# A change to a kernel

A Trainium2 kernel in Tile for eight cores. Each change is traced through the code before it is run; then its result is given, and at the end why.

## The inputs

From the reference program:

~~~python
D_MODEL = 2048
BATCH = 1
SEQ = 512
DEPTH = 1
GMLP_WIDTH = 1024
GMLP_GROUPS = 8
GMLP_GROUP_DIM = GMLP_WIDTH // GMLP_GROUPS
CHUNK = 128
ATTN_HEADS = 8
HEAD_DIM = 128
ATTN_WIDTH = ATTN_HEADS * HEAD_DIM
Q_LORA_RANK = 512
IDX_HEADS = 16
IDX_HEAD_DIM = 64
IDX_ROPE_DIM = 32
INDEX_TOPK = 256
QUERY_BLOCK = 128
ROPE_THETA = 10000.0
FFN_HIDDEN = -(-8 * D_MODEL // (3 * 256)) * 256
N_MOD = 6
NORM_EPS = 1e-6
COL_UV = 0
COL_QLAT = COL_UV + 2 * GMLP_WIDTH
COL_K = COL_QLAT + Q_LORA_RANK
COL_V = COL_K + ATTN_WIDTH
COL_KIDX = COL_V + ATTN_WIDTH
COL_IDXW = COL_KIDX + IDX_HEAD_DIM
COL_GATE = COL_IDXW + IDX_HEADS
IN_COLS = COL_GATE + 2 * D_MODEL
kernel_name = "hybrid_gmlp_dsa_gated_block"
_drawn_inputs = setup_float32
def setup_float32(seed: int = 0) -> dict:
    key = jax.random.key(0)
    ks = iter(jax.random.split(key, 32))
    f32 = jnp.float32
    def nrm(shape, scale):
        return jax.random.normal(next(ks), shape, f32) * scale
    def gain(shape):
        return 1.0 + 0.1 * jax.random.normal(next(ks), shape, f32)
    L = DEPTH
    return {
        "x": nrm((BATCH, SEQ, D_MODEL), 1.0),
        "c": nrm((BATCH, D_MODEL), 1.0),
        "w_mod": nrm((L, D_MODEL, N_MOD * D_MODEL), 0.5 * D_MODEL ** -0.5),
        "b_mod": nrm((L, N_MOD * D_MODEL), 0.01),
        "g_pre_mix": gain((L, D_MODEL)),
        "g_post_mix": gain((L, D_MODEL)),
        "w_in": nrm((L, D_MODEL, IN_COLS), D_MODEL ** -0.5),
        "gmlp_ln_g": gain((L, GMLP_WIDTH)),
        "gmlp_ln_b": nrm((L, GMLP_WIDTH), 0.02),
        "gmlp_w_s": nrm((L, GMLP_GROUPS, CHUNK, CHUNK), CHUNK ** -0.5),
        "gmlp_b_s": gain((L, GMLP_GROUPS, CHUNK)),
        "q_lat_norm_g": gain((L, Q_LORA_RANK)),
        "w_q_up": nrm((L, Q_LORA_RANK, ATTN_WIDTH), Q_LORA_RANK ** -0.5),
        "w_qidx_up": nrm((L, Q_LORA_RANK, IDX_HEADS * IDX_HEAD_DIM), Q_LORA_RANK ** -0.5),
        "kidx_ln_g": gain((L, IDX_HEAD_DIM)),
        "kidx_ln_b": nrm((L, IDX_HEAD_DIM), 0.02),
        "w_proj_a": nrm((L, GMLP_WIDTH, D_MODEL), GMLP_WIDTH ** -0.5),
        "w_proj_b": nrm((L, ATTN_WIDTH, D_MODEL), ATTN_WIDTH ** -0.5),
        "w_out": nrm((L, D_MODEL, D_MODEL), D_MODEL ** -0.5),
        "g_pre_ffn": gain((L, D_MODEL)),
        "g_post_ffn": gain((L, D_MODEL)),
        "w_ffn_gate": nrm((L, D_MODEL, FFN_HIDDEN), D_MODEL ** -0.5),
        "w_ffn_up": nrm((L, D_MODEL, FFN_HIDDEN), D_MODEL ** -0.5),
        "w_ffn_down": nrm((L, FFN_HIDDEN, D_MODEL), FFN_HIDDEN ** -0.5),
    }
def setup_float32(seed=0):
    import zlib
    import numpy as np
    out = dict(_drawn_inputs(seed))
    spreads = {}
    factors = {'b_mod': 3.15,
     'gmlp_ln_b': 21.95,
     'q_lat_norm_g': 2.831,
     'kidx_ln_g': 3.442,
     'kidx_ln_b': 8.0,
     'gmlp_ln_g': 2.705}
    for name, (base, spread) in spreads.items():
        noise = np.random.default_rng([zlib.crc32(name.encode()), seed]).standard_normal(out[name].shape)
        drawn = base * np.exp(spread * noise) if base else spread * noise
        out[name] = __import__('jax').numpy.asarray(drawn.astype(out[name].dtype))
    for name, factor in factors.items():
        out[name] = (out[name] * factor).astype(out[name].dtype)
    return out
def setup_inputs():
    return {k: jnp.asarray(v).astype(jnp.bfloat16) for k, v in setup_float32(0).items()}
~~~

## The kernel

This version passes the check below. Parts that the changes do not touch are left out, as marked.

~~~python
import numpy as np
import ml_dtypes
import concourse.bass as bass
import concourse.tile as tile
from concourse import mybir
from concourse.kernels.custom_comms.mesh import tile_mesh_einops_device
BF = mybir.dt.bfloat16
F32 = mybir.dt.float32
I32 = mybir.dt.int32
ALU = mybir.AluOpType
ACTF = mybir.ActivationFunctionType
G8 = [list(range(8))]
E8 = ("core_a", "core_b", "hbm")
NEG = -1e30
EPS = 1e-6
def input_shard_spec():
    return {
        "g_pre_mix": (None, E8),
        "g_post_mix": (None, E8),
        "g_pre_ffn": (None, E8),
        "g_post_ffn": (None, E8),
        "gmlp_ln_g": (None, E8),
# ... lines 23 to 33 left out
def _consts():
    bf = ml_dtypes.bfloat16
    c = {}
    perm = np.zeros((128, 128), np.float32)
    for d in range(64):
        perm[d + 64, d] = -1.0
        perm[d, d + 64] = 1.0
    s = np.arange(128)
    triu = (s[:, None] <= s[None, :]).astype(np.float32)
    cau = np.where(s[None, :] <= s[:, None], 0.0, NEG)
    grp8 = (s[:, None] // 8 == s[None, :] // 8).astype(np.float32)
    grp64 = (s[:, None] % 64 == s[None, :] % 64).astype(np.float32)
    c["cbf"] = np.concatenate([np.eye(128), grp8, grp64, perm, triu, cau], 1).astype(np.float32).astype(bf)
    inv = 1.0 / (10000.0 ** (np.arange(0, 128, 2, dtype=np.float32) / np.float32(128)))
    ang = np.arange(512, dtype=np.float32)[:, None] * inv[None, :].astype(np.float32)
    cos, sin = np.cos(ang).astype(np.float32), np.sin(ang).astype(np.float32)
    c["cs"] = np.concatenate([cos.T, cos.T, ], 0).astype(np.float32)
    c["cs"] = np.concatenate([c["cs"], np.concatenate([sin.T, sin.T], 0)], 1).astype(bf)
    inv = 1.0 / (10000.0 ** (np.arange(0, 32, 2, dtype=np.float32) / np.float32(32)))
    ang = np.arange(512, dtype=np.float32)[:, None] * inv[None, :].astype(np.float32)
    cos, sin = np.cos(ang).astype(np.float32), np.sin(ang).astype(np.float32)
    rope = np.concatenate([cos, cos, -sin, sin], 1)
    q = np.arange(512)
    cb = np.where(q[None, :] <= q[:, None], 0.0, NEG).astype(np.float32)
    pc = np.zeros((8, 128, 320), np.float32)
    for r in range(8):
        for t in range(4):
            tok = t * 128 + r * 16 + np.arange(16)
            for h in range(2):
                p = h * 64 + t * 16 + np.arange(16)
                pc[r, p, 0:64] = rope[tok]
                pc[r, p, 64:320] = cb[tok][:, h * 256:(h + 1) * 256]
    c["pc"] = pc
    return c
def kernel(tc, ins, outs):
    nc = tc.nc
    pid = nc.sync.partition_id()
    pidg = nc.gpsimd.partition_id()
    pidv = nc.vector.partition_id()
    cst = {k: nc.inline_tensor(v, name="cst_" + k) for k, v in _consts().items()}
    with tc.sbuf_pool(name="sb", bufs=1) as sb, tc.psum_pool(name="psp", bufs=8) as psp:
        with tc.manual_schedule(engines={mybir.EngineType.PE}):
            _body(tc, ins, outs, sb, psp, pid, pidg, pidv, cst)
def _body(tc, ins, outs, sb, psp, pid, pidg, pidv, cst):
    nc = tc.nc
    PE, ACT, DVE, POOL, SP = nc.tensor, nc.scalar, nc.vector, nc.gpsimd, nc.sync
    out = outs[0]
    AX = mybir.AxisListType.X
    def T(shape, dt, name, tag=None, bufs=None):
        kw = {}
        if tag:
            kw["tag"] = tag
        if bufs:
            kw["bufs"] = bufs
        return sb.tile(shape, dt, name=name, **kw)
    cnt = [0]
    def ps(shape=(128, 512), dt=F32):
        cnt[0] += 1
        return psp.tile(list(shape), dt, name=f"ps{cnt[0]}", tag="ps")
    def uq(p):
        cnt[0] += 1
        return f"{p}{cnt[0]}"
    wl = []
    def wdma(o, i, depth=4):
        ins_ = SP.dma_start(out=o, in_=i)
        if len(wl) >= depth:
            tc.add_manual_dep(
                ins_.ins, wl[-depth].ins.name,
                mybir.DependencyInfo(mybir.DependencyClass.Sync, mybir.DependencyReason.DATA),
                reason="pace",
            )
        wl.append(ins_)
    def xchg(o, i, stream, **kw):
        tile_mesh_einops_device(tc, o, i, replica_groups=G8, stream=stream, **kw)
    def mm(o, l, r, a, b):
        PE.matmul(o, l, r, start=a, stop=b)
    fillers = []
    debt = [0.0]
    def fill(us):
        us += debt[0]
        while us > 0 and fillers:
            try:
                us -= next(fillers[0])
            except StopIteration:
                fillers.pop(0)
        debt[0] = us if fillers else 0.0
    def drain(gen):
        for _ in gen:
            pass
    def fill_until(gen):
        while gen in fillers:
            g = fillers[0]
            drain(g)
            fillers.pop(0)
    def dep(later, earlier):
        tc.add_manual_dep(later.ins, earlier.ins.name,
                          mybir.DependencyInfo(mybir.DependencyClass.Sync, mybir.DependencyReason.DATA), reason="order")
    def act_table(name, after=()):
        p = ACT.preload_act_table_set(name)
        for a in after:
            dep(p, a)
        return p
    act_table("natural_log_exp_and_others")
    epsT = T([128, 1], F32, "epsT")
    DVE.memset(epsT[:], EPS)
    nhalf = T([128, 4], F32, "nhalf")
    DVE.memset(nhalf[:], -0.5)
    ones = T([128, 1], BF, "ones")
    DVE.memset(ones[:], 1.0)
    lb1 = T([2, 128], BF, "lb1")
    DVE.memset(lb1[:], 1.0)
    xts = []
    for t in range(4):
        xt = T([128, 2048], BF, f"xt{t}", "x4", 6)
        wdma(xt[:], ins["x"][0, t * 128:(t + 1) * 128, :])
        xts.append(xt)
        if t == 0:
            cbf = T([128, 768], BF, "cbf")
            SP.dma_start(out=cbf[:], in_=cst["cbf"][:])
    ident, _, _, perm, triu, cau = (cbf[:, i * 128:(i + 1) * 128] for i in range(6))
    prow = T([41, 128], BF, "prow")
    POOL.dma_start(out=prow[24:40, :], in_=ins["c"][0, :].rearrange("(k p) -> k p", p=128))
    for h in range(2):
        POOL.dma_start(
            out=prow[h:12:2, :],
            in_=ins["b_mod"][0, :].rearrange("(q r h p) -> h r q p", q=6, r=8, p=128)[h, bass.ds(pidg, 1)].squeeze(0),
        )
    for i, nm in enumerate(["g_pre_mix", "g_post_mix", "g_pre_ffn", "g_post_ffn"]):
# ... lines 162 to 171 left out
    for ch in range(4):
        for q in range(2):
            wdma(wm_m[:, ch * 4:ch * 4 + 4, q, :], wmv[:, ch * 4:ch * 4 + 4, q, bass.ds(pid, 1), :].squeeze(2))
    win = ins["w_in"][0].rearrange("(k p) c -> p k c", p=128)
    def load_cols(dst, base, width, mult, nch, dyn=True):
        step = 16 // nch
        for ch in range(nch):
            sl = slice(ch * step, (ch + 1) * step)
            src = win[:, sl, bass.ds(pid * mult + base, width)] if dyn else win[:, sl, base:base + width]
            wdma(dst[:, sl, :], src)
    wql = T([128, 16, 512], BF, "wql", "big", 4)
# ... lines 183 to 185 left out
    pc = T([128, 320], F32, "pc")
    wdma(pc[:], cst["pc"][:][bass.ds(pid, 1)].squeeze(0))
    ropei, cb = pc[:, 0:64], pc[:, 64:320]
    cf = T([128, 384], F32, "cf")
# ... lines 190 to 209 left out
    def load_mod(w_, qi, q):
        for ch in range(4):
            wdma(w_[:, ch * 4:ch * 4 + 4, qi, :], wmv[:, ch * 4:ch * 4 + 4, q, bass.ds(pid, 1), :].squeeze(2))
    load_mod(wm_r[0], 0, 2)
    load_mod(wm_r[0], 1, 3)
    wm_r.append(T([128, 16, 2, 256], BF, "wm_r1", "big", 4))
    load_mod(wm_r[1], 0, 4)
    load_mod(wm_r[1], 1, 5)
    xown = T([128, 4, 256], BF, "xown")
    wdma(xown[:], ins["x"][0].rearrange("(t r i) (s c) -> r (i s) t c", r=8, i=16, s=8)[bass.ds(pid, 1)].squeeze(0))
    wpab = T([128, 2, 8, 256], BF, "wpab", "w8b", 1)
    wpa, wpb = wpab[:, 0], wpab[:, 1]
# ... lines 222 to 231 left out
    POOL.dma_start(out=rw1[1:2, :], in_=ins["gmlp_b_s"][0])
    POOL.dma_start(out=lb1[0:1, :], in_=ins["gmlp_ln_b"][0:1, :])
    def rstd_act(dst, src, mul, P=128):
        l_ = T([P, 1], F32, uq("ln"), "ln", 4)
        ACT.activation(l_[:], src, ACTF.Ln, bias=epsT[0:P], scale=mul)
        return ACT.activation(dst, l_[:], ACTF.Exp, scale=-0.5)
    def rstd_pool(dst, src, n, mul, P=128):
        v_ = T([P, n], F32, uq("rv"), "rv", 4)
        DVE.tensor_scalar(out=v_[:], in0=src, scalar1=mul, scalar2=EPS, op0=ALU.mult, op1=ALU.add)
        POOL.tensor_tensor(out=dst, in0=v_[:], in1=nhalf[0:P, 0:n], op=ALU.pow)
    hT = T([128, 16, 512], BF, "hT", "h16", 1)
    ss = T([128, 4, 2], F32, "ss")
    prm = T([128, 41], F32, "prm")
    cT = T([128, 16], BF, "cT")
    SPL = 1024
    for t in range(4):
        xt = xts[t]
        jk = T([128, SPL], BF, uq("jk"), "t2k", 5)
        jk2 = T([128, 1024], BF, uq("jk2"), "t2k", 5)
        ACT.activation(jk[:], xt[:, 0:SPL], ACTF.Square, accum_out=ss[:, t, 0:1])
        DVE.tensor_tensor_reduce(out=jk2[:, 0:2048 - SPL], in0=xt[:, SPL:2048], in1=xt[:, SPL:2048], scale=1.0, scalar=0.0, op0=ALU.mult, op1=ALU.add, accum_out=ss[:, t, 1:2])
        s1 = T([128, 1], F32, uq("s1"), "s1", 2)
        DVE.tensor_tensor(out=s1[:], in0=ss[:, t, 0:1], in1=ss[:, t, 1:2], op=ALU.add)
        rs = T([128, 1], F32, uq("rs"), "rs", 2)
        xr_last = rstd_act(rs[:], s1[:], 1.0 / 2048)
        DVE.tensor_scalar(out=xt[:], in0=xt[:], scalar1=rs[:], scalar2=None, op0=ALU.mult)
        for hf in range(2):
            tp = ps((128, 8, 128), BF)
            for j in range(8):
                PE.transpose(tp[:, j, :], xt[:, (hf * 8 + j) * 128:(hf * 8 + j + 1) * 128], ident)
            dst = hT[:, hf * 8:hf * 8 + 8, t * 128:(t + 1) * 128]
            if hf == 0:
                ACT.copy(out=dst, in_=tp[:])
            else:
                DVE.tensor_copy(out=dst, in_=tp[:])
    pps = ps((128, 42), BF)
    PE.transpose(pps[:, 0:41], prow[:], ident[0:41, 0:41])
    DVE.tensor_copy(out=prm[:], in_=pps[:, 0:41])
    DVE.tensor_copy(out=cT[:], in_=pps[:, 24:40])
    def mod_cols(w_, dst):
        for q in range(2):
            for h in range(2):
                for k in range(16):
                    mm(dst[:, q * 2 + h:q * 2 + h + 1], w_[:, k, q, h * 128:(h + 1) * 128], cT[:, k:k + 1], k == 0, k == 15)
    mps = ps((128, 4))
    mod_cols(wm_m, mps)
    mraw = T([128, 4], F32, "mraw")
    msrc = T([128, 4], F32, "msrc")
    DVE.tensor_tensor(out=mraw[:], in0=mps[:], in1=prm[:, 0:4], op=ALU.add)
    DVE.scalar_tensor_tensor(out=msrc[:, 0:2], in0=mraw[:, 2:4], scalar=1.0, in1=prm[:, 12:14], op0=ALU.add, op1=ALU.mult)
    DVE.tensor_copy(out=msrc[:, 2:4], in_=mraw[:, 0:2])
    mall = T([128, 8, 4], F32, "mall")
    xchg(mall[:], msrc[:], "A", repeat="R p f -> S p R f")
    hor = T([128, 16, 64], BF, "hor", "t2k", 5)
    for hf in range(2):
        js = slice(hf * 8, hf * 8 + 8)
        DVE.tensor_copy(
            out=hor[:, js, :].rearrange("p j (t i) -> p j t i", t=4),
            in_=hT[:, js, :].rearrange("p j (t r i) -> p j t r i", r=8, i=16)[:, :, :, bass.ds(pidv, 1), :].squeeze(3),
        )
    ho = T([128, 16, 64], BF, "ho", "t2k", 5)
    def ab1(j):
        return mall[:, j // 2, j % 2:j % 2 + 1], mall[:, j // 2, 2 + j % 2:3 + j % 2]
    for j in range(16):
        a, b = ab1(j)
        DVE.tensor_scalar(out=ho[:, j, :], in0=hor[:, j, :], scalar1=a, scalar2=b, op0=ALU.mult, op1=ALU.add)
    for j in range(16):
        a, b = ab1(j)
        if 9 <= j < 13:
            ACT.activation(hT[:, j, :], hT[:, j, :], ACTF.Identity, bias=b, scale=a)
        else:
            (POOL if j >= 13 else DVE).tensor_scalar(out=hT[:, j, :], in0=hT[:, j, :], scalar1=a, scalar2=b, op0=ALU.mult, op1=ALU.add)
    tg = T([128, 4, 512], BF, "tg")
    gact = []
    tbl_n = []
    def gates(pair):
        pss = [ps(), ps()]
        for k in range(16):
            for m in range(2):
                c0 = pair * 256 + m * 128
                mm(pss[m][:], wg[:, k, c0:c0 + 128], hT[:, k, :], k == 0, k == 15)
            yield 0.53
        for m in range(2):
            if pair == 0:
                i_ = ACT.activation(tg[:, m, :], pss[m][:], ACTF.Tanh, scale=0.5)
                dep(i_, tbl_g)
                gact.append(i_)
            else:
                e = T([128, 512], F32, uq("ge"), "t2k", 5)
                dep(ACT.activation(e[:], pss[m][:], ACTF.Exp, scale=-1.0), tbl_n[0])
                POOL.tensor_scalar(out=e[:], in0=e[:], scalar1=1e30, scalar2=1.0, op0=ALU.min, op1=ALU.add)
                with nc.allow_low_precision("gate"):
                    DVE.reciprocal(tg[:, 2 + m, :], e[:])
    vg = T([128, 4, 128], F32, "vg")
    va = T([128, 4, 128], BF, "va")
    vst = T([128, 4, 6], F32, "vst")
    vsG = T([128, 8, 24], F32, "vsG")
    def f_v():
        for t in range(4):
            vp = ps((128, 256))
            for k in range(16):
                mm(vp[:], hT[:, k, t * 128:(t + 1) * 128], wuv[:, k, 2:4, :].rearrange("p a b -> p (a b)"), k == 0, k == 15)
                if k % 4 == 3:
                    yield 0.53
            gact.append(ACT.activation(vg[:, t, :], vp[:, 0:128], ACTF.Gelu_apprx_tanh))
            ACT.copy(out=va[:, t, :], in_=vp[:, 128:256])
            DVE.bn_stats(vst[:, t, :], vg[:, t, :])
        xchg(vsG[:], vst[:].rearrange("p a b -> p (a b)"), "A", repeat="R p f -> S p R f")
    uT = T([128, 512], BF, "uT")
    def f_u():
        up = ps()
        for k in range(16):
            mm(up[:], wuv[:, k, 0, :], hT[:, k, :], k == 0, k == 15)
            if k % 2:
                yield 0.53
        gact.append(ACT.activation(uT[:], up[:], ACTF.Gelu_apprx_tanh))
        tbl_n.append(act_table("natural_log_exp_and_others", gact))
    wsT = T([128, 128], BF, "wsT")
    Rsv = T([128, 128], F32, "Rsv")
    def f_sp0():
        wsp = ps((128, 128), BF)
        PE.transpose(wsp[:], wsr[:], ident)
        DVE.tensor_tensor(out=wsT[:], in0=wsp[:], in1=triu, op=ALU.mult)
        yield 0.1
    def f_sp1():
        rp = ps((1, 128))
        mm(rp[:], ones[:], wsT[:], True, True)
        ACT.copy(out=rw1[0:1, :], in_=rp[:])
        yield 0.1
    def f_sp2():
        rp2 = ps((128, 128))
        mm(rp2[:], lb1[:], rw1[:], True, True)
        ACT.copy(out=Rsv[:], in_=rp2[:])
        yield 0.1
# ... lines 366 to 369 left out
    def rope_a(src, nm):
        xb = T([128, 512], BF, uq("xb"), "t1k", 9)
        ACT.copy(out=xb[:], in_=src[:])
        t1 = T([128, 512], F32, uq("t1"), "t2k", 5)
        POOL.tensor_tensor(out=t1[:], in0=xb[:], in1=cosT, op=ALU.mult)
        rope_s[nm] = (xb, t1)
    def rope_b(dst, nm):
        xb, t1 = rope_s[nm]
        rp = ps()
        mm(rp[:], perm, xb[:], True, True)
        t2 = T([128, 512], F32, uq("t2"), "t2k", 5)
        DVE.tensor_tensor(out=t2[:], in0=rp[:], in1=sinT, op=ALU.mult)
        POOL.tensor_tensor(out=dst[:], in0=t1[:], in1=t2[:], op=ALU.add)
    def f_k():
        kp = ps()
        for k in range(16):
            mm(kp[:], wuv[:, k, 1, :], hT[:, k, :], k == 0, k == 15)
            if k % 2:
                yield 0.53
        rope_a(kp, "k")
    def f_q():
        qp2 = ps()
        qlv = qlG[:].rearrange("p r (k t i) -> p k t r i", k=4, i=16)
        for k in range(4):
            mm(qp2[:].rearrange("p (t r i) -> p t r i", r=8, i=16), wq[:, k, :], qlv[:, k], k == 0, k == 3)
        rope_a(qp2, "q")
        yield 1.05
    def f_rk():
        rope_b(kT, "k")
        yield 0.26
    def f_rq():
        rope_b(qT, "q")
        yield 0.26
    m2raw = T([128, 8], F32, "m2raw")
    m2s = T([128, 8], F32, "m2s")
# ... lines 405 to 407 left out
    ab2 = T([128, 2, 2, 8], F32, "ab2")
    def f_mod(g):
        mp = ps((128, 4))
        mod_cols(wm_r[g], mp)
        DVE.tensor_tensor(out=m2raw[:, g * 4:g * 4 + 4], in0=mp[:], in1=prm[:, 4 + 4 * g:8 + 4 * g], op=ALU.add)
        yield 1.3
        if g == 1:
            POOL.tensor_tensor(out=m2s[:, 0:2], in0=m2raw[:, 0:2], in1=prm[:, 14:16], op=ALU.mult)
            DVE.scalar_tensor_tensor(out=m2s[:, 2:4], in0=m2raw[:, 4:6], scalar=1.0, in1=prm[:, 16:18], op0=ALU.add, op1=ALU.mult)
            POOL.tensor_copy(out=m2s[:, 4:6], in_=m2raw[:, 2:4])
            POOL.tensor_tensor(out=m2s[:, 6:8], in0=m2raw[:, 6:8], in1=prm[:, 18:20], op=ALU.mult)
            xchg(m2G[:], m2s[:], "A", repeat="R p f -> S p R f")
            POOL.tensor_copy(out=ab2[:, 0], in_=m2G[:, :, 2:4].rearrange("p s h -> p h s"))
            POOL.tensor_copy(out=ab2[:, 1], in_=m2G[:, :, 4:6].rearrange("p s h -> p h s"))
    def f_W():
        for dst, c0 in ((Wm, 0), (Wf, 6)):
            wp = ps((128, 256))
            for h in range(2):
                lb = T([128, 16, 8], F32, uq("lb"), "lb", 2)
                POOL.tensor_copy(out=lb[:], in_=m2G[:, :, c0 + h].unsqueeze(1).to_broadcast([128, 16, 8]))
                mm(wp[:, h * 128:(h + 1) * 128], lb[:].rearrange("p a b -> p (a b)"), identf, True, True)
            ACT.copy(out=dst[:], in_=wp[:])
        yield 0.8
    yaG = {}
    def f_sv():
        vmv = T([128, 4, 2], F32, "vmv")
        for t in range(4):
            DVE.bn_aggr(vmv[:, t, :], vsG[:, :, t * 6:t * 6 + 6])
        vrs = T([128, 4], F32, "vrs")
        rstd_pool(vrs[:], vmv[:, :, 1], 4, 1.0)
        vln = T([128, 4, 128], BF, "vln", "t1k", 9)
        for t in range(4):
            DVE.tensor_scalar(out=vln[:, t, :], in0=vg[:, t, :], scalar1=vmv[:, t, 0:1], scalar2=vrs[:, t:t + 1], op0=ALU.subtract, op1=ALU.mult)
        svp = ps()
        for c in range(4):
            mm(svp[:, c * 128:(c + 1) * 128], vln[:, c, :], wsT[:], True, True)
        sv = T([128, 512], F32, "sv", "t2k", 5)
        DVE.scalar_tensor_tensor(
            out=sv[:].rearrange("p (c t) -> p c t", c=4), in0=svp[:].rearrange("p (c t) -> p c t", c=4), scalar=prm[:, 40:41],
            in1=Rsv[:].unsqueeze(1).to_broadcast([128, 4, 128]), op0=ALU.mult, op1=ALU.add)
        ya = T([128, 512], BF, "ya", "t1k", 9)
        POOL.tensor_tensor(out=ya[:], in0=sv[:], in1=uT[:], op=ALU.mult)
        yaG["t"] = T([128, 8, 512], BF, "yaG", "y8", 2)
        xchg(yaG["t"][:], ya[:], "A", repeat="R p f -> S p R f")
        yield 0.4
    pa = T([128, 2, 512], BF, "pa")
    def f_pa():
        for m in range(2):
            pp_ = ps()
            for k in range(8):
                mm(pp_[:], wpa[:, k, m * 128:(m + 1) * 128], yaG["t"][:, k, :], k == 0, k == 7)
                if k % 2:
                    yield 0.53
            DVE.scalar_tensor_tensor(out=pa[:, m, :], in0=tg[:, m, :], scalar=1.0, in1=pp_[:], op0=ALU.add, op1=ALU.mult)
    tbl_g = act_table("gelu_apprx_tanh_and_others", [xr_last])
    g_sv, g_q, g_rq = f_sv(), f_q(), f_rq()
    fillers.extend([gates(0), f_v(), f_sp0(), f_u(), f_sp1(), f_k(), f_sp2(), g_q, f_rk(), g_sv, g_rq, gates(1), f_mod(0), f_mod(1), f_pa()])
    qps = ps((128, 256))
    for k in range(16):
        for h in range(2):
            mm(qps[h * 64:h * 64 + 64, :], ho[:, k, :], wql[:, k, h * 256:(h + 1) * 256], k == 0, k == 15)
    kps = ps((128, 80))
    for k in range(16):
        for h in range(2):
            mm(kps[h * 64:h * 64 + 64, :], ho[:, k, :], wki[:, k, :], k == 0, k == 15)
    jq = T([128, 256], BF, "jq", "t1k", 9)
    sq = T([128, 1], F32, "sq")
    ACT.activation(jq[:], qps[:], ACTF.Square, accum_out=sq[:])
    sqp = ps((128, 1))
    mm(sqp[:], grp64, sq[:], True, True)
    rq = T([128, 1], F32, "rq")
    rstd_pool(rq[:], sqp[:], 1, 1.0 / 512)
    qn = T([128, 256], BF, "qn")
    DVE.tensor_scalar(out=qn[:], in0=qps[:], scalar1=rq[:], scalar2=None, op0=ALU.mult)
# ... lines 482 to 488 left out
    DVE.tensor_scalar(out=kn[:], in0=kps[0:64, 0:64], scalar1=mv[:, 0:1], scalar2=rk[:], op0=ALU.subtract, op1=ALU.mult)
# ... lines 490 to 496 left out
    DVE.tensor_tensor(out=ka[:], in0=kn[:, 0:32], in1=ropei[0:64, 0:32], op=ALU.mult)
    ACT.copy(out=kro[:, :, 32:64], in_=kn[:, 32:64].unsqueeze(1).to_broadcast([64, 2, 32]))
    DVE.tensor_tensor(out=kro[:, :, 0:32], in0=ka[:].unsqueeze(1).to_broadcast([64, 2, 32]), in1=kb_[:].unsqueeze(1).to_broadcast([64, 2, 32]), op=ALU.add)
    fill(1.2)
    qtp = ps((128, 2, 128), BF)
    for j in range(2):
        PE.transpose(qtp[:, j, :], qn[:, j * 128:(j + 1) * 128], ident)
    qlo = T([128, 2, 2, 64], BF, "qlo")
    DVE.tensor_tensor(out=qlo[:], in0=qtp[:].rearrange("p j (h q) -> p h j q", h=2),
                      in1=prm[:, 20:24].rearrange("p (h j) -> p h j", h=2).unsqueeze(3).to_broadcast([128, 2, 2, 64]), op=ALU.mult)
    fill(0.5)
    ktp = ps((128, 64), BF)
    def ktr():
        PE.transpose(ktp[:], kro[:].rearrange("p a b -> p (a b)"), ident[0:64, 0:64])
        kio = T([128, 64], BF, "kio")
        DVE.tensor_copy(out=kio[:], in_=ktp[:])
        xchg(kiG[:], kio[:], "B", repeat="R p f -> S p R f")
    kiG = T([128, 8, 64], BF, "kiG")
    wix = T([128, 16], F32, "wix")
    DVE.tensor_scalar(out=wix[:], in0=kps[:, 64:80], scalar1=1.0 / 32, scalar2=None, op0=ALU.mult)
# ... lines 517 to 525 left out
    def bc(a, b):
        return ropei[:, a:b].unsqueeze(1).to_broadcast([128, 8, b - a])
    DVE.tensor_tensor(out=ra[:], in0=qp[:, :, 0:32], in1=bc(0, 32), op=ALU.mult)
    DVE.tensor_tensor(out=rb[:, :, 0:16], in0=qp[:, :, 16:32], in1=bc(32, 48), op=ALU.mult)
    DVE.tensor_tensor(out=rb[:, :, 16:32], in0=qp[:, :, 0:16], in1=bc(48, 64), op=ALU.mult)
    DVE.tensor_tensor(out=qr[:, :, 0:32], in0=ra[:], in1=rb[:], op=ALU.add)
    ACT.copy(out=qr[:, :, 32:64], in_=qp[:, :, 32:64])
    xchg(qlG[:], qlo[:].rearrange("p h j t -> p (h j t)"), "C", repeat="R p f -> S p R f")
    for h in range(2):
        sl = slice(h * 64, h * 64 + 64)
        POOL.tensor_tensor(
            out=dw[sl],
            in0=ident[sl, sl].unsqueeze(1).to_broadcast([64, 8, 64]),
            in1=wix[sl, h * 8:h * 8 + 8].unsqueeze(2).to_broadcast([64, 8, 64]),
            op=ALU.mult,
        )
    fill(1.2)
    qip = ps((128, 4, 128), BF)
    for a in range(4):
        PE.transpose(qip[:, a, :], qr[:, 2 * a:2 * a + 2, :].rearrange("p a b -> p (a b)"), ident)
    qiT = T([128, 4, 128], BF, "qiT")
    ACT.copy(out=qiT[:], in_=qip[:])
    kin = T([128, 512], BF, "kin", "t1k", 9)
    DVE.tensor_copy(out=kin[:].rearrange("p (t r i) -> p t r i", r=8, i=16), in_=kiG[:].rearrange("p r (t i) -> p t r i", i=16))
    fill(1.0)
    rls = T([128, 8, 512], BF, "rls", "y8", 2)
    for a in range(4):
        lps = [ps(), ps()]
        for e in range(2):
            es = slice(e * 64, e * 64 + 64)
            mm(lps[e][:], qiT[es, a, :], kin[es, :], True, True)
        ACT.activation(rls[:, 2 * a, :], lps[0][:], ACTF.Relu)
        DVE.tensor_scalar(out=rls[:, 2 * a + 1, :], in0=lps[1][:], scalar1=0.0, scalar2=None, op0=ALU.max)
        fill(0.3)
    fill(0.5)
    sps = ps((128, 256))
    for p in range(8):
        for h in range(2):
            mm(sps[h * 64:h * 64 + 64, :], dw[:, p, :], rls[:, p, h * 256:(h + 1) * 256], p == 0, p == 7)
    so = T([128, 256], F32, "so", "t1k", 9)
    sw = T([128, 256], F32, "sw", "t1k", 9)
    DVE.tensor_tensor(out=so[:], in0=sps[:], in1=cb, op=ALU.add)
    fill_until(g_sv)
    tl = T([128, 128], F32, "tl")
    cur = so
    for r in range(16):
        DVE.max(out=tl[:, r * 8:r * 8 + 8], in_=cur[:])
        if r < 15:
            DVE.match_replace(out=sw[:], in_to_replace=tl[:, r * 8:r * 8 + 8], in_values=cur[:], imm_value=-3e38)
            cur = sw
    tb = T([64, 128], F32, "tb")
    DVE.tensor_copy(out=tb[:], in_=tl[64:128, :])
    cm = T([64, 129], F32, "cm")
    DVE.tensor_tensor(out=cm[:, 0:127], in0=tl[0:64, 0:127], in1=tb[:, 126::-1], op=ALU.min)
    DVE.tensor_copy(out=cm[:, 127:128], in_=tl[0:64, 127:128])
    DVE.tensor_copy(out=cm[:, 128:129], in_=tb[:, 127:128])
    th = T([128, 1], F32, "th")
    th0 = T([64, 1], F32, "th0")
    DVE.reduce_max(th0[:], cm[:], axis=AX)
    DVE.tensor_scalar(out=th[0:64], in0=th0[:], scalar1=-1e29, scalar2=None, op0=ALU.max)
    DVE.tensor_scalar(out=th[64:128], in0=th0[:], scalar1=-1e29, scalar2=None, op0=ALU.max)
    mb = T([128, 256], BF, "mb")
    DVE.tensor_scalar(out=mb[:], in0=so[:], scalar1=th[:], scalar2=NEG, op0=ALU.is_lt, op1=ALU.mult)
    mG = T([128, 4, 512], BF, "mG", "x4", 6)
    with tc.collective(replica_groups=G8, shared_outs=[mG[:]], sems=1, stream="B") as cc:
        inc = 0
        for h in range(2):
            inc += cc.remote_dma_broadcast_einops(
                mG[:, :, h * 256:(h + 1) * 256], mb[h * 64:(h + 1) * 64, :], remote_sem=cc.sems[0],
                repeat="R (t i) f -> S (R i) t f", sizes=dict(t=4, i=16))
        cc.wait_inc(cc.sems[0], inc, acquire=[mG[:]])
    scale = 128.0 ** -0.5
    yb = T([128, 512], BF, "yb")
    ptT = T([128, 4, 512], BF, "ptT", "x4", 6)
    ast = {}
    def att_a(t):
        n = (t + 1) * 128
        ap_ = ps()
        mm(ap_[:, 0:n], qT[:, t * 128:(t + 1) * 128], kT[:, 0:n], True, True)
        am = T([128, 512], F32, uq("am"), "t2k", 5)
        mk = cau if t == 0 else mG[:, t, 0:n]
        mx = T([128, 1], F32, uq("mx"), "mx", 4)
        DVE.tensor_tensor_reduce(out=am[:, 0:n], in0=ap_[:, 0:n], in1=mk, scale=1.0, scalar=-3e38, op0=ALU.add, op1=ALU.max, accum_out=mx[:])
        DVE.tensor_scalar(out=mx[:], in0=mx[:], scalar1=-scale, scalar2=None, op0=ALU.mult)
        pb = T([128, 512], BF, uq("pb"), "t1k", 9)
        sm = T([128, 1], F32, uq("sm"), "sm", 4)
        i_ = ACT.activation(pb[:, 0:n], am[:, 0:n], ACTF.Exp, bias=mx[:], scale=scale, accum_out=sm[:])
        dep(i_, tbl_n[0])
        DVE.reciprocal(sm[:], sm[:])
        DVE.tensor_scalar(out=pb[:, 0:n], in0=pb[:, 0:n], scalar1=sm[:], scalar2=None, op0=ALU.mult)
        ast[t] = pb
    def att_b(t):
        pb = ast[t]
        tp = ps((128, 4, 128), BF)
        for kt in range(t + 1):
            PE.transpose(tp[:, kt, :], pb[:, kt * 128:(kt + 1) * 128], ident)
        ACT.copy(out=ptT[:, 0:t + 1, t * 128:(t + 1) * 128], in_=tp[:, 0:t + 1, :])
    def att_c(t):
        yp = ps((128, 128))
        for kt in range(t + 1):
            mm(yp[:], va[:, kt, :], ptT[:, kt, t * 128:(t + 1) * 128], kt == 0, kt == t)
        DVE.tensor_copy(out=yb[:, t * 128:(t + 1) * 128], in_=yp[:])
    ybG = T([128, 2, 8, 256], BF, "ybG", "y8", 2)
    def yb_ag(hf):
        xchg(ybG[:, hf], yb[:, hf * 256:hf * 256 + 256], "B", repeat="R p f -> S p R f")
    mgT = T([128, 2, 512], BF, "mgT")
    def proj_b(hf):
        sl = slice(hf * 256, hf * 256 + 256)
        for m in range(2):
            pp_ = ps((128, 256))
            for k in range(8):
                mm(pp_[:], wpb[:, k, m * 128:(m + 1) * 128], ybG[:, hf, k, :], k == 0, k == 7)
            tm = T([128, 256], BF, uq("tm"), "t1k", 9)
            DVE.scalar_tensor_tensor(out=tm[:], in0=tg[:, 2 + m, sl], scalar=2.0, in1=pp_[:], op0=ALU.mult, op1=ALU.mult)
            DVE.tensor_tensor(out=mgT[:, m, sl], in0=tm[:], in1=pa[:, m, sl], op=ALU.add)
    wf = []
    ks = [(0, 6), (6, 11), (11, 16)]
    def load_ffn():
        wgv = ins["w_ffn_gate"][0].rearrange("(k p) c -> p k c", p=128)
        wuv2 = ins["w_ffn_up"][0].rearrange("(k p) c -> p k c", p=128)
        for a, b in ks:
            w_ = T([128, 6, 1408], BF, f"wf{a}", "big", 4)
            for k in range(a, b):
                wdma(w_[:, k - a, 0:704], wgv[:, k, :])
                wdma(w_[:, k - a, 704:1408], wuv2[:, k, :])
            wf.append(w_)
        wd = T([128, 4, 2048], BF, "wd", "big", 4)
        wdx = T([128, 2, 2048], BF, "wdx", "w8b", 1)
        wdv = ins["w_ffn_down"][0]
        for u in range(4):
            wdma(wd[:, u, :], wdv[u * 128:u * 128 + 128, :])
        wdma(wdx[:, 0, :], wdv[512:640, :])
        wdma(wdx[64:128, 1, :], wdv[640:704, :])
        return [wd[:, 0], wd[:, 1], wd[:, 2], wd[:, 3], wdx[:, 0]], wdx[64:128, 1, :]
    x1 = T([128, 4, 256], F32, "x1")
    def rowstat(src):
        jk = T([128, 256], BF, uq("jg"), "jg", 2)
        sg = T([128, 1], F32, uq("sg"), "sg", 4)
        ACT.activation(jk[:], src, ACTF.Square, accum_out=sg[:])
        return sg
    def rowrstd(sg):
        tp = ps((128, 1))
        mm(tp[:], grp8, sg[:], True, True)
        r = T([128, 1], F32, uq("gr"), "gr", 4)
        rstd_act(r[:], tp[:], 1.0 / 2048)
        return r
    def rs_send(src, rc, stream):
        xchg(rc[:], src, stream, rearrange="R (S i) (s c) -> S (i s) R c", sizes=dict(S=8, i=16, s=8, c=256))
    def rs_sum(rc):
        sp_ = ps((128, 256))
        for r in range(8):
            mm(sp_[:], ident, rc[:, r, :], r == 0, r == 7)
        return sp_
    st = [dict() for _ in range(8)]
    def c_wout(t):
        pm = T([128, 2048], BF, uq("pm"), "x4", 6)
        for n in range(4):
            op_ = ps()
            for m in range(2):
                mm(op_[:], mgT[:, m, t * 128:(t + 1) * 128], wo[:, m, n * 512:(n + 1) * 512], m == 0, m == 1)
            if n % 2 == 0:
                ACT.mul(out=pm[:, n * 512:(n + 1) * 512], in_=op_[:], mul=0.5)
            else:
                DVE.tensor_scalar(out=pm[:, n * 512:(n + 1) * 512], in0=op_[:], scalar1=0.5, scalar2=None, op0=ALU.mult)
        st[t]["rc"] = T([128, 8, 256], BF, uq("rc"), "x4", 6)
        rs_send(pm[:], st[t]["rc"], "C")
    def c_sum(t):
        st[t]["mp"] = rs_sum(st[t]["rc"])
        st[t]["sg"] = rowstat(st[t]["mp"][:])
    def c_n1(t):
        mp = st[t]["mp"]
        r1 = rowrstd(st[t]["sg"])
        tmx = T([128, 256], F32, uq("tmx"), "t1k", 9)
        DVE.scalar_tensor_tensor(out=tmx[:], in0=mp[:], scalar=r1[:], in1=Wm[:], op0=ALU.mult, op1=ALU.mult)
        DVE.tensor_tensor(out=x1[:, t, :], in0=tmx[:], in1=xown[:, t, :], op=ALU.add)
        st[t]["sg"] = rowstat(x1[:, t, :])
    def c_n2(t):
        r2 = rowrstd(st[t]["sg"])
        h2 = T([128, 256], BF, uq("h2"), "h2", 2)
        DVE.tensor_scalar(out=h2[:], in0=x1[:, t, :], scalar1=r2[:], scalar2=None, op0=ALU.mult)
        st[t]["h2"] = h2
    def c_tr(t):
        h2 = st[t]["h2"]
        tp = ps((128, 2, 16, 8), BF)
        for h in range(2):
            PE.transpose(tp[:, h].rearrange("p a b -> p (a b)"), h2[:, h * 128:(h + 1) * 128], ident)
        h2f = T([128, 2, 16, 8], F32, uq("h2f"), "t1k", 9)
        h2s = T([128, 2, 8, 16], BF, uq("h2s"), "h2s", 2)
        DVE.tensor_tensor(out=h2f[:], in0=tp[:], in1=ab2[:, 0].unsqueeze(2).to_broadcast([128, 2, 16, 8]), op=ALU.mult)
        DVE.tensor_tensor(out=h2s[:].rearrange("p h s i -> p h i s"), in0=h2f[:], in1=ab2[:, 1].unsqueeze(2).to_broadcast([128, 2, 16, 8]), op=ALU.add)
        xchg(h2G[:, t], h2s[:].rearrange("p a b c -> p (a b c)"), "D", repeat="R p f -> S p R f")
    def wcol(k, ci):
        for w_, (a, b) in zip(wf, ks):
            if a <= k < b:
                w_ = w_[:, k - a]
                break
        if ci[0] == "M":
            return w_[:, 640 + 704 * ci[1]:704 + 704 * ci[1]]
        kind, m = ci
        return w_[:, (0 if kind == "G" else 704) + m * 128:(0 if kind == "G" else 704) + m * 128 + 128]
    def ffn_gu(hf):
        tsl = slice(hf * 256, hf * 256 + 256)
        h2v = h2G[:].rearrange("p t r (h s i) -> p t r h s i", h=2, s=8)
        sgs = {}
        def col(ci):
            p_ = ps((128, 256))
            for jj in range(16):
                s, h = jj // 2, jj % 2
                rhs = h2v[:, 2 * hf:2 * hf + 2, :, h, s, :].rearrange("p t r i -> p (t r) i")
                if ci == "M":
                    for e in range(2):
                        mm(p_[e * 64:e * 64 + 64].rearrange("p (a i) -> p a i", i=16), wcol(jj, ("M", e)), rhs, jj == 0, jj == 15)
                else:
                    mm(p_[:].rearrange("p (a i) -> p a i", i=16), wcol(jj, ci), rhs, jj == 0, jj == 15)
            return p_
        def silu(g_, P, dst):
            e = T([128, 256], F32, uq("e"), "t1k", 9)
            ACT.activation(e[0:P], g_, ACTF.Exp, scale=-1.0)
            DVE.tensor_scalar(out=e[0:P], in0=e[0:P], scalar1=1e30, scalar2=1.0, op0=ALU.min, op1=ALU.add)
            DVE.reciprocal(e[0:P], e[0:P])
            DVE.tensor_tensor(out=dst, in0=g_, in1=e[0:P], op=ALU.mult)
        for ci in ["M", ("G", 0), ("G", 1), ("U", 0), ("G", 2), ("U", 1), ("G", 3), ("U", 2), ("G", 4), ("U", 3), ("U", 4)]:
# ... lines 748 to 756 left out
            else:
                DVE.tensor_tensor(out=aT[:, ci[1], tsl], in0=p_[:], in1=sgs[ci[1]][:], op=ALU.mult)
            yield 2.1
    def d_down(t):
        pf = T([128, 2048], BF, uq("pf"), "x4", 6)
        tk = slice(t * 128, t * 128 + 128)
        for n in range(4):
            cs_ = slice(n * 512, n * 512 + 512)
            op_ = ps()
            mm(op_[:], aT[64:128, 5, tk], wdt[:, cs_], True, False)
# ... lines 767 to 770 left out
            else:
                DVE.tensor_copy(out=pf[:, cs_], in_=op_[:])
            yield 1.5
        st[4 + t]["rc"] = T([128, 8, 256], BF, uq("rc"), "x4", 6)
        rs_send(pf[:], st[4 + t]["rc"], "C")
    def d_sum(t):
        fp = rs_sum(st[4 + t]["rc"])
        st[4 + t]["fp"] = fp
        st[4 + t]["sg"] = rowstat(fp[:])
    def d_out(t):
        fp = st[4 + t]["fp"]
        r1 = rowrstd(st[4 + t]["sg"])
        tmx = T([128, 256], F32, uq("tmx"), "t1k", 9)
        DVE.scalar_tensor_tensor(out=tmx[:], in0=fp[:], scalar=r1[:], in1=Wf[:], op0=ALU.mult, op1=ALU.mult)
        fo = T([128, 256], BF, uq("fo"), "fo", 2)
        DVE.tensor_tensor(out=fo[:], in0=tmx[:], in1=x1[:, t, :], op=ALU.add)
        og = T([128, 2048], BF, uq("og"), "x4", 6)
        xchg(og[:], fo[:], "D", repeat="R (i s) c -> S (R i) (s c)", sizes=dict(i=16, s=8, c=256))
        SP.dma_start(out=out[0, t * 128:(t + 1) * 128, :], in_=og[:])
    wds, wdt = load_ffn()
    h2G = T([128, 4, 8, 256], BF, "h2G", "h16", 1)
    fill_until(g_rq)
    att_a(0)
    att_a(1)
    fill(2.5)
    att_b(0)
    att_b(1)
    fill(0.5)
    att_c(0)
    att_c(1)
    yb_ag(0)
    att_a(2)
    att_a(3)
    fill(4)
    att_b(2)
    att_b(3)
    fill(100)
    att_c(2)
    att_c(3)
    yb_ag(1)
    proj_b(0)
    drain(f_W())
    c_wout(0)
    c_wout(1)
    proj_b(1)
    c_sum(0)
    c_wout(2)
    c_n1(0)
    c_sum(1)
    c_wout(3)
    c_n2(0)
    c_n1(1)
    c_tr(0)
    c_n2(1)
    c_sum(2)
    c_tr(1)
    c_n1(2)
# ... lines 828 to 833 left out
    aT = T([128, 6, 512], BF, "aT", "y8", 2)
    drain(ffn_gu(0))
    drain(d_down(0))
    drain(d_down(1))
    g = ffn_gu(1)
    next(g)
    next(g)
    d_sum(0)
    next(g)
    d_out(0)
    next(g)
    d_sum(1)
    next(g)
    d_out(1)
    drain(g)
    drain(d_down(2))
    g = d_down(3)
    next(g)
    next(g)
    next(g)
    d_sum(2)
    next(g)
    d_out(2)
    drain(g)
    d_sum(3)
    d_out(3)
~~~

## The check

Each version is built for the chip and then run in the instruction-level simulator with its race detector on. The run must end, and the outputs must be finite and agree with the reference within bounds. A version can fail by a data race, a semaphore race, a deadlock, NaN or inf, wrong values, a read of memory that it has not written, or a refusal by the build. The simulator fills memory that was never written with NaN and refuses most reads of bytes that still belong to an earlier tile. Tile gives a tile its slot at its first write; tiles of one tag take their slots in the order in which the code first writes them, while other ready work may be reordered; a deadlock over slots is found when the kernel is built. The race detector takes semaphore waits and drains, with what follows from them, as order. Queue order serves between TensorE's matmuls and transposes, except in the row-tile case below; on another engine it does not order a compute instruction's write after an earlier compute instruction's read, whatever the distance. It also counts as data races, when nothing orders them, two engines on one PSUM bank and 32-partition quadrant, reads included; two matmuls from different row tiles of one tiling mode into one bank and quadrant; and two Pool instructions in which different Q7 cores both read or both write the same 16 partitions, the cores being counted from each operand's start partition. A wait on an engine's compute instruction covers its earlier compute instructions. Most reads of SBUF or PSUM bytes last written under another tensor's name are refused, padding included.

## Change 1, to the kernel above

~~~diff
--- before.py
+++ after.py
@@ -72,7 +72,7 @@
     pidv = nc.vector.partition_id()
     cst = {k: nc.inline_tensor(v, name="cst_" + k) for k, v in _consts().items()}
     with tc.sbuf_pool(name="sb", bufs=1) as sb, tc.psum_pool(name="psp", bufs=8) as psp:
-        with tc.manual_schedule(engines={mybir.EngineType.PE}):
+        with tc.manual_schedule(engines={mybir.EngineType.PE, mybir.EngineType.DVE, mybir.EngineType.Activation, mybir.EngineType.Pool}):
             _body(tc, ins, outs, sb, psp, pid, pidg, pidv, cst)
 def _body(tc, ins, outs, sb, psp, pid, pidg, pidv, cst):
     nc = tc.nc
@@ -109,11 +109,24 @@
         PE.matmul(o, l, r, start=a, stop=b)
     fillers = []
     debt = [0.0]
+    bg = []
+    bgdebt = [0.0]
+    def bgpull(us):
+        bgdebt[0] += us
+        while bgdebt[0] > 0 and bg:
+            try:
+                bgdebt[0] -= next(bg[0])
+            except StopIteration:
+                bg.pop(0)
+        if not bg:
+            bgdebt[0] = 0.0
     def fill(us):
         us += debt[0]
         while us > 0 and fillers:
             try:
-                us -= next(fillers[0])
+                c = next(fillers[0])
+                us -= c
+                bgpull(c)
             except StopIteration:
                 fillers.pop(0)
         debt[0] = us if fillers else 0.0
@@ -122,9 +135,11 @@
             pass
     def fill_until(gen):
         while gen in fillers:
-            g = fillers[0]
-            drain(g)
-            fillers.pop(0)
+            try:
+                bgpull(next(fillers[0]))
+            except StopIteration:
+                fillers.pop(0)
+        debt[0] = 0.0
     def dep(later, earlier):
         tc.add_manual_dep(later.ins, earlier.ins.name,
                           mybir.DependencyInfo(mybir.DependencyClass.Sync, mybir.DependencyReason.DATA), reason="order")
@@ -244,35 +259,65 @@
     prm = T([128, 41], F32, "prm")
     cT = T([128, 16], BF, "cT")
     SPL = 1024
-    for t in range(4):
+    def x_sq(t):
         xt = xts[t]
         jk = T([128, SPL], BF, uq("jk"), "t2k", 5)
         jk2 = T([128, 1024], BF, uq("jk2"), "t2k", 5)
         ACT.activation(jk[:], xt[:, 0:SPL], ACTF.Square, accum_out=ss[:, t, 0:1])
         DVE.tensor_tensor_reduce(out=jk2[:, 0:2048 - SPL], in0=xt[:, SPL:2048], in1=xt[:, SPL:2048], scale=1.0, scalar=0.0, op0=ALU.mult, op1=ALU.add, accum_out=ss[:, t, 1:2])
-        s1 = T([128, 1], F32, uq("s1"), "s1", 2)
+        s1 = T([128, 1], F32, uq("s1"), "s1", 4)
         DVE.tensor_tensor(out=s1[:], in0=ss[:, t, 0:1], in1=ss[:, t, 1:2], op=ALU.add)
-        rs = T([128, 1], F32, uq("rs"), "rs", 2)
-        xr_last = rstd_act(rs[:], s1[:], 1.0 / 2048)
-        DVE.tensor_scalar(out=xt[:], in0=xt[:], scalar1=rs[:], scalar2=None, op0=ALU.mult)
+        return s1
+    def x_rs(s1):
+        rs = T([128, 1], F32, uq("rs"), "rs", 4)
+        xr.append(rstd_act(rs[:], s1[:], 1.0 / 2048))
+        return rs
+    def x_sc(t, rs):
+        DVE.tensor_scalar(out=xts[t][:], in0=xts[t][:], scalar1=rs[:], scalar2=None, op0=ALU.mult)
+    def x_ev(t):
         for hf in range(2):
             tp = ps((128, 8, 128), BF)
             for j in range(8):
-                PE.transpose(tp[:, j, :], xt[:, (hf * 8 + j) * 128:(hf * 8 + j + 1) * 128], ident)
+                PE.transpose(tp[:, j, :], xts[t][:, (hf * 8 + j) * 128:(hf * 8 + j + 1) * 128], ident)
             dst = hT[:, hf * 8:hf * 8 + 8, t * 128:(t + 1) * 128]
             if hf == 0:
                 ACT.copy(out=dst, in_=tp[:])
             else:
                 DVE.tensor_copy(out=dst, in_=tp[:])
+    xr = []
+    q0 = x_sq(0)
+    r0 = x_rs(q0)
+    q1 = x_sq(1)
+    x_sc(0, r0)
+    r1 = x_rs(q1)
+    q2 = x_sq(2)
+    x_sc(1, r1)
+    x_ev(0)
+    r2 = x_rs(q2)
+    q3 = x_sq(3)
+    x_sc(2, r2)
+    x_ev(1)
+    r3 = x_rs(q3)
+    x_sc(3, r3)
     pps = ps((128, 42), BF)
     PE.transpose(pps[:, 0:41], prow[:], ident[0:41, 0:41])
     DVE.tensor_copy(out=prm[:], in_=pps[:, 0:41])
     DVE.tensor_copy(out=cT[:], in_=pps[:, 24:40])
+    x_ev(2)
+    x_ev(3)
+    xr_last = xr[-1]
     def mod_cols(w_, dst):
         for q in range(2):
             for h in range(2):
                 for k in range(16):
                     mm(dst[:, q * 2 + h:q * 2 + h + 1], w_[:, k, q, h * 128:(h + 1) * 128], cT[:, k:k + 1], k == 0, k == 15)
+    hor = T([128, 16, 64], BF, "hor", "t2k", 5)
+    for hf in range(2):
+        js = slice(hf * 8, hf * 8 + 8)
+        DVE.tensor_copy(
+            out=hor[:, js, :].rearrange("p j (t i) -> p j t i", t=4),
+            in_=hT[:, js, :].rearrange("p j (t r i) -> p j t r i", r=8, i=16)[:, :, :, bass.ds(pidv, 1), :].squeeze(3),
+        )
     mps = ps((128, 4))
     mod_cols(wm_m, mps)
     mraw = T([128, 4], F32, "mraw")
@@ -282,13 +327,6 @@
     DVE.tensor_copy(out=msrc[:, 2:4], in_=mraw[:, 0:2])
     mall = T([128, 8, 4], F32, "mall")
     xchg(mall[:], msrc[:], "A", repeat="R p f -> S p R f")
-    hor = T([128, 16, 64], BF, "hor", "t2k", 5)
-    for hf in range(2):
-        js = slice(hf * 8, hf * 8 + 8)
-        DVE.tensor_copy(
-            out=hor[:, js, :].rearrange("p j (t i) -> p j t i", t=4),
-            in_=hT[:, js, :].rearrange("p j (t r i) -> p j t r i", r=8, i=16)[:, :, :, bass.ds(pidv, 1), :].squeeze(3),
-        )
     ho = T([128, 16, 64], BF, "ho", "t2k", 5)
     def ab1(j):
         return mall[:, j // 2, j % 2:j % 2 + 1], mall[:, j // 2, 2 + j % 2:3 + j % 2]
@@ -429,12 +467,14 @@
             ACT.copy(out=dst[:], in_=wp[:])
         yield 0.8
     yaG = {}
-    def f_sv():
-        vmv = T([128, 4, 2], F32, "vmv")
+    vmv = T([128, 4, 2], F32, "vmv")
+    vrs = T([128, 4], F32, "vrs")
+    def f_sva():
         for t in range(4):
             DVE.bn_aggr(vmv[:, t, :], vsG[:, :, t * 6:t * 6 + 6])
-        vrs = T([128, 4], F32, "vrs")
         rstd_pool(vrs[:], vmv[:, :, 1], 4, 1.0)
+        yield 0.0
+    def f_sv():
         vln = T([128, 4, 128], BF, "vln", "t1k", 9)
         for t in range(4):
             DVE.tensor_scalar(out=vln[:, t, :], in0=vg[:, t, :], scalar1=vmv[:, t, 0:1], scalar2=vrs[:, t:t + 1], op0=ALU.subtract, op1=ALU.mult)
@@ -460,8 +500,12 @@
                     yield 0.53
             DVE.scalar_tensor_tensor(out=pa[:, m, :], in0=tg[:, m, :], scalar=1.0, in1=pp_[:], op0=ALU.add, op1=ALU.mult)
     tbl_g = act_table("gelu_apprx_tanh_and_others", [xr_last])
-    g_sv, g_q, g_rq = f_sv(), f_q(), f_rq()
-    fillers.extend([gates(0), f_v(), f_sp0(), f_u(), f_sp1(), f_k(), f_sp2(), g_q, f_rk(), g_sv, g_rq, gates(1), f_mod(0), f_mod(1), f_pa()])
+    def lazy(fn, c):
+        fn()
+        yield c
+    g_a0 = lazy(lambda: att_a(0), 0.1)
+    fillers.extend([gates(0), f_v(), f_sp0(), f_u(), f_sp1(), f_sva(), f_k(), f_sp2(), f_sv(), f_q(), f_rk(), f_mod(0), f_rq(), f_mod(1), f_pa(),
+                    g_a0, gates(1), lazy(lambda: att_b(0), 0.1), lazy(lambda: att_c(0), 0.1)])
     qps = ps((128, 256))
     for k in range(16):
         for h in range(2):
@@ -565,35 +609,40 @@
     so = T([128, 256], F32, "so", "t1k", 9)
     sw = T([128, 256], F32, "sw", "t1k", 9)
     DVE.tensor_tensor(out=so[:], in0=sps[:], in1=cb, op=ALU.add)
-    fill_until(g_sv)
     tl = T([128, 128], F32, "tl")
-    cur = so
-    for r in range(16):
-        DVE.max(out=tl[:, r * 8:r * 8 + 8], in_=cur[:])
-        if r < 15:
-            DVE.match_replace(out=sw[:], in_to_replace=tl[:, r * 8:r * 8 + 8], in_values=cur[:], imm_value=-3e38)
-            cur = sw
-    tb = T([64, 128], F32, "tb")
-    DVE.tensor_copy(out=tb[:], in_=tl[64:128, :])
-    cm = T([64, 129], F32, "cm")
-    DVE.tensor_tensor(out=cm[:, 0:127], in0=tl[0:64, 0:127], in1=tb[:, 126::-1], op=ALU.min)
-    DVE.tensor_copy(out=cm[:, 127:128], in_=tl[0:64, 127:128])
-    DVE.tensor_copy(out=cm[:, 128:129], in_=tb[:, 127:128])
-    th = T([128, 1], F32, "th")
-    th0 = T([64, 1], F32, "th0")
-    DVE.reduce_max(th0[:], cm[:], axis=AX)
-    DVE.tensor_scalar(out=th[0:64], in0=th0[:], scalar1=-1e29, scalar2=None, op0=ALU.max)
-    DVE.tensor_scalar(out=th[64:128], in0=th0[:], scalar1=-1e29, scalar2=None, op0=ALU.max)
-    mb = T([128, 256], BF, "mb")
-    DVE.tensor_scalar(out=mb[:], in0=so[:], scalar1=th[:], scalar2=NEG, op0=ALU.is_lt, op1=ALU.mult)
     mG = T([128, 4, 512], BF, "mG", "x4", 6)
-    with tc.collective(replica_groups=G8, shared_outs=[mG[:]], sems=1, stream="B") as cc:
-        inc = 0
-        for h in range(2):
-            inc += cc.remote_dma_broadcast_einops(
-                mG[:, :, h * 256:(h + 1) * 256], mb[h * 64:(h + 1) * 64, :], remote_sem=cc.sems[0],
-                repeat="R (t i) f -> S (R i) t f", sizes=dict(t=4, i=16))
-        cc.wait_inc(cc.sems[0], inc, acquire=[mG[:]])
+    def topk():
+        cur = so
+        for r in range(16):
+            DVE.max(out=tl[:, r * 8:r * 8 + 8], in_=cur[:])
+            yield 0.46
+            if r < 15:
+                DVE.match_replace(out=sw[:], in_to_replace=tl[:, r * 8:r * 8 + 8], in_values=cur[:], imm_value=-3e38)
+                cur = sw
+                yield 0.46
+        tb = T([64, 128], F32, "tb")
+        DVE.tensor_copy(out=tb[:], in_=tl[64:128, :])
+        cm = T([64, 129], F32, "cm")
+        DVE.tensor_tensor(out=cm[:, 0:127], in0=tl[0:64, 0:127], in1=tb[:, 126::-1], op=ALU.min)
+        DVE.tensor_copy(out=cm[:, 127:128], in_=tl[0:64, 127:128])
+        DVE.tensor_copy(out=cm[:, 128:129], in_=tb[:, 127:128])
+        th = T([128, 1], F32, "th")
+        th0 = T([64, 1], F32, "th0")
+        DVE.reduce_max(th0[:], cm[:], axis=AX)
+        DVE.tensor_scalar(out=th[0:64], in0=th0[:], scalar1=-1e29, scalar2=None, op0=ALU.max)
+        DVE.tensor_scalar(out=th[64:128], in0=th0[:], scalar1=-1e29, scalar2=None, op0=ALU.max)
+        mb = T([128, 256], BF, "mb")
+        DVE.tensor_scalar(out=mb[:], in0=so[:], scalar1=th[:], scalar2=NEG, op0=ALU.is_lt, op1=ALU.mult)
+        with tc.collective(replica_groups=G8, shared_outs=[mG[:]], sems=1, stream="B") as cc:
+            inc = 0
+            for h in range(2):
+                inc += cc.remote_dma_broadcast_einops(
+                    mG[:, :, h * 256:(h + 1) * 256], mb[h * 64:(h + 1) * 64, :], remote_sem=cc.sems[0],
+                    repeat="R (t i) f -> S (R i) t f", sizes=dict(t=4, i=16))
+            cc.wait_inc(cc.sems[0], inc, acquire=[mG[:]])
+        yield 2.0
+    g_topk = topk()
+    bg.append(g_topk)
     scale = 128.0 ** -0.5
     yb = T([128, 512], BF, "yb")
     ptT = T([128, 4, 512], BF, "ptT", "x4", 6)
@@ -789,27 +838,28 @@
         SP.dma_start(out=out[0, t * 128:(t + 1) * 128, :], in_=og[:])
     wds, wdt = load_ffn()
     h2G = T([128, 4, 8, 256], BF, "h2G", "h16", 1)
-    fill_until(g_rq)
-    att_a(0)
+    fill_until(g_a0)
+    while bg and fillers:
+        fill(0.5)
+    bgpull(100)
+    fill(3.0)
     att_a(1)
+    att_a(2)
+    att_a(3)
     fill(2.5)
-    att_b(0)
     att_b(1)
     fill(0.5)
-    att_c(0)
     att_c(1)
     yb_ag(0)
-    att_a(2)
-    att_a(3)
-    fill(4)
     att_b(2)
+    fill(1.0)
+    att_c(2)
     att_b(3)
     fill(100)
-    att_c(2)
     att_c(3)
     yb_ag(1)
+    drain(f_W())
     proj_b(0)
-    drain(f_W())
     c_wout(0)
     c_wout(1)
     proj_b(1)
~~~

### Trace

1. The diff, hunk by hunk.
 - `manual_schedule` now also covers DVE, Activation and Pool.
 - New `bg`, `bgdebt`, `bgpull`; `fill` calls `bgpull(c)`; `fill_until` pulls one yield at a time and sets `debt[0] = 0.0`.
 - The x prologue is split into `x_sq`, `x_rs`, `x_sc`, `x_ev`; tags `s1` and `rs` go from 2 to 4; `pps` sits between `x_ev(1)` and `x_ev(2)`.
 - `hor` (tag `t2k`) moves ahead of `mod_cols(wm_m, mps)`.
 - `f_sva` is split from `f_sv`; `vmv` and `vrs` move out.
 - The filler list is reordered and gains lazy `att_a(0)`, `att_b(0)`, `att_c(0)`, with `gates(1)` after `g_a0`.
 - The top-k becomes generator `topk` in `bg`, with the `mG` collective inside; `fill_until(g_sv)` goes.
 - The attention tail is reordered; `f_W` runs before `proj_b(0)`.

2. Manual order on four engines. Can an instruction wait on a later one? `dep(i_, tbl_g)` names a load created before any filler runs. `tbl_n[0]` is appended in `f_u`, which precedes `att_a(0)` and `gates(1)` in the list. `tbl_n` depends on `gact`, filled by `gates(0)`, `f_v` and `f_u`, all earlier. The printed dependencies point backwards.

3. Prologue. Calls run sq0, rs0, sq1, sc0, rs1, sq2, sc1, ev0, rs2, sq3, sc2, ev1, rs3, sc3, pps, ev2, ev3. Each `x_sc(t)` precedes `x_ev(t)`, so the transposes read scaled rows. Four `s1` and four `rs` slots hold all four t. `t2k` has 5 slots; `jk` and `jk2` are only written, so each frees after its instruction. `xr_last = xr[-1]` is the Exp of t = 3, and `tbl_g` comes later. This closes.

4. `hor`. It reads all of `hT`, complete after `x_ev(3)`, and precedes the in-place scaling `hT[:, j, :]`. It still copies unscaled data, and `ho` applies `a` and `b`. The values are unchanged.

5. `f_sva`. It reads `vsG`, written by the exchange at the end of `f_v`, earlier in the list. `f_sv` reads `vmv` and `vrs` after it. Order on stream A stays mall, vsG, yaG, m2G. Closed.

6. Slots in the new interleaving. For `t1k` (9) the live set during top-k is `so`, `sw`, the xb of k, `vln` then `ya`, and the xb of q: at most six of the printed tiles. Later `pb` of t = 0..3 is four. For `ps` (8): `gates` holds 2, `lps` 2, a main tile or two more. For `x4` (6): the four xt tiles are dead before `mG` and `ptT`. For `y8` (2): `rls` ends at `sps`, `yaG` ends in `f_pa`, and `ybG` comes after. No slot cycle shows.

7. Does `topk` finish before its readers? It costs 31 × 0.46 + 2.0 = 16.26. `att_a(0)` uses `cau`, not `mG`. `att_a(1)` comes after `bgpull(100)`, which empties `bg`. So `mG` is written before `mG[:, t, 0:n]` is read.

8. Are lazily named functions defined in time? The printed fills before `bg.append` total 1.2 + 0.5 + 1.2 + 1.0 + 4 × 0.3 + 0.5 = 5.6, less than `gates(0)` at 16 × 0.53 = 8.48. `att_a` lies near the end of the list, and its `def` runs before `fill_until(g_a0)`. Closed.

9. Now `yb`. It is written in quarters by `att_c(t)`: `yb[:, t * 128:(t + 1) * 128]`. `yb_ag(0)` sends `yb[:, 0:256]`, so both `att_c(0)` and `att_c(1)` must stand ahead of it. `att_c(1)` is called directly. `att_c(0)` is now the last filler, behind `gates(1)` and `att_b(0)`. Do the fills between `fill_until(g_a0)` and `yb_ag(0)` reach it?

10. Is `bg` empty when `fill_until(g_a0)` ends? Filler costs up to `g_a0` are: gates(0) 8.48, f_v 8.48, f_sp0 0.1, f_u 4.24, f_sp1 0.1, f_k 4.24, f_sp2 0.1, f_sv 0.4, f_q 1.05, f_rk 0.26, f_mod(0) 1.3, f_rq 0.26, f_mod(1) 1.3, f_pa 4.24, g_a0 0.1. The sum is 34.65. Less 5.6 leaves about 29, each microsecond passed to `bgpull`, against 16.26. Fills in the left-out lines 482 to 525 would have to take over 12 more to change this. On the printed lines `bg` is empty, and `while bg and fillers: fill(0.5)` makes no trip.

11. The remaining list is then `gates(1)` (16 yields of 0.53), `att_b(0)`, `att_c(0)`, and `fill_until` has set the debt to 0.
 - `fill(3.0)`: 6 yields, 3.18, debt -0.18.
 - `fill(2.5)`: 2.32 to spend, 5 yields, 2.65, debt -0.33.
 - `fill(0.5)`: 0.17 to spend, 1 yield, debt -0.36.
 That is 12 of 16 yields. `gates(1)` is still at k = 12 when `att_c(1)` and `yb_ag(0)` are emitted. `att_b(0)` and `att_c(0)` come out only in the following `fill(1.0)` (0.64, 2 yields) and `fill(100)`.

12. Can the scheduler mend this? Dependencies come from the accesses in code order. The exchange precedes `att_c(0)`, so the later write to `yb[:, 0:128]` is held behind that read, not ahead of it. `yb` has its own tag and one tile; its first write is `att_c(1)` into columns 128 to 255. Columns 0 to 127 therefore have no writer under that name when the exchange reads them. The exchange copies never-written bytes into `ybG[:, 0]` on all eight cores, and `proj_b(0)` would multiply them.

13. Remaining places. `att_b(1)` writes `ptT[:, 0:2, 128:256]`, and `att_c(1)` reads just those. `att_c(2)` follows `att_b(2)`, and `att_c(3)` follows `att_b(3)`. `proj_b` reads `tg[:, 2 + m]` after `fill(100)`, so `gates(1)` is complete by then. `f_W` reads `m2G` after `f_mod(1)`. These hold. `d_down`, `ffn_gu` and `input_shard_spec` are partly left out, and nothing in the finding rests on them.

14. Weighing. The slot and ordering suspicions close on the printed lines. One fault does not depend on timing: the emission order puts `yb_ag(0)` ahead of `att_c(0)` by four yields of `gates(1)`. The first symptom should be the exchange's read of unwritten `yb[:, 0:128]`; NaN in the projection would be the later consequence if the read itself were let through. Only large fills in unseen lines could shift the count.

Verdict before the run: it reads memory that it has not written, or goes out of bounds (chance of passing: 6 in 100).

### Result

The version read memory that it had not written, or went out of bounds.

~~~text
concourse.bass_interp.WorkerFailure: Worker process crashed during simulation: 1 (exit code 1), 3 (exit code 1), 7 (exit code 1), 8 (exit code 1)
Worker 1 raised RuntimeError: Attempt to read data for sbuf tensor yb_726 (id: 112) accessed memory that's partially uninitialized
(The other workers' errors are in this exception's `raised`, and on stderr.)
~~~

## Trying a fix

Steps 9 to 12 found this fault. Worker 1 names `yb_726`, partially uninitialized: `yb_ag(0)` sends `yb[:, 0:256]` while `att_c(0)` still waits behind `gates(1)`. A repair must emit `att_c(0)` first; direct calls do so whatever the filler counts, and leave `gates(1)` spread out.

~~~diff
--- before.py
+++ after.py
@@ -506,5 +506,5 @@
     g_a0 = lazy(lambda: att_a(0), 0.1)
     fillers.extend([gates(0), f_v(), f_sp0(), f_u(), f_sp1(), f_sva(), f_k(), f_sp2(), f_sv(), f_q(), f_rk(), f_mod(0), f_rq(), f_mod(1), f_pa(),
-                    g_a0, gates(1), lazy(lambda: att_b(0), 0.1), lazy(lambda: att_c(0), 0.1)])
+                    g_a0, gates(1)])
     qps = ps((128, 256))
     for k in range(16):
@@ -848,6 +848,8 @@
     att_a(3)
     fill(2.5)
+    att_b(0)
     att_b(1)
     fill(0.5)
+    att_c(0)
     att_c(1)
     yb_ag(0)
~~~

Both halves of `yb[:, 0:256]` now have a writer ahead of `yb_ag(0)`, so the exchange waits for both copies. The first probability tile stays live until `att_b(0)`; four `pb` tiles fit in nine `t1k` slots, and two gate tiles plus short attention tiles fit in eight `ps` slots. `fill(100)` still finishes `gates(1)` before `proj_b(0)`. A race or a wrong value that the stopped run hid is the main remaining risk. Chance of passing: 83 in 100.

The patched version passed the check.

The run confirms that `att_c(0)` ahead of `yb_ag(0)` is enough for the check, and that the stopped run hid no second fault that the check finds; the patched version was not run on a chip. The patch cures the fault and adds no explicit wait: the exchange waits for the copy in `att_c(0)` because it reads what that copy writes. It gives up `att_b(0)` and `att_c(0)` as fillers, a small part of the change, while `att_a(0)` stays one. The two hunks were tested only together.

## Why change 1 failed

Tile orders conflicting accesses to a tile as the code emits them, so a write emitted after the send waits behind it and cannot supply it. Before the change, `att_c(0)` and `att_c(1)` were called directly ahead of `yb_ag(0)`, whatever the filler budgets. On a chip the result would be wrong: the send would carry stale SBUF bytes into `ybG[:, 0]`, and the value written later is never sent (not run).

The trace in hindsight. The verdict was right, and step 11 decided it, with step 12 showing that the scheduler cannot help. Step 11 has one false clause: "come out only in the following `fill(1.0)` (0.64, 2 yields) and `fill(100)`". Those 2 yields reach only 14 of 16, so `att_b(0)` and `att_c(0)` come out in `fill(100)` alone.

Step 4 says `hor` "reads all of `hT`"; through `bass.ds(pidv, 1)` it reads 64 of the 512 columns in each of 16 chunks. Step 6 lists the xb of k, `vln`, `ya` and the xb of q as live during top-k, but on the printed lines the last top-k instructions are emitted while `f_u` runs, before `f_k`, `f_sv` and `f_q`; its bound of six still holds. None of these affects the outcome.

Step 10 rested on there being no large fills in the left-out lines. The message does not show when `bg` emptied, but the failed run and the pass of the patched version together bear out that `att_c(0)` came too late. The sums 34.65, 16.26 and 5.6 recount correctly.

To carry over. When a producer moves into a budgeted filler queue, check that it is emitted before the first reader of its output. Either the count of yields pulled by then must reach past it, or a direct call of the producer or a drain to that filler must stand ahead of the reader.
